# A change to a kernel

A Trainium2 kernel in raw Bass. Each change is traced through the code before it is run; then its result is given, and at the end why.

## The inputs

From the reference program:

~~~python
D_MODEL = 1024
BATCH = 1
SEQ = 512
DEPTH = 2
DEC_BATCH = 8
DEC_SEQ = 8
PAST_LEN = 512
PAGE_SIZE = 128
N_MIXERS = 2
N_NSA_LAYERS = (DEPTH + 1) // 2
N_GDN_LAYERS = DEPTH // 2
NSA_HEAD_DIM = 64
NSA_HEADS = D_MODEL // NSA_HEAD_DIM
NSA_KV_GROUPS = 4
NSA_Q_WIDTH = NSA_HEADS * NSA_HEAD_DIM
NSA_KV_WIDTH = NSA_KV_GROUPS * NSA_HEAD_DIM
NSA_N_KV = 6
NSA_CACHED = 4
NSA_IN = NSA_Q_WIDTH + NSA_N_KV * NSA_KV_WIDTH + 3 * NSA_HEADS
CMP_BLOCK = 32
CMP_STRIDE = 16
SEL_BLOCK = 64
SEL_TOP_N = 8
WINDOW = 512
NSA_Q_BLOCK = 64
FORCE_BONUS = 1e4
REL_BUCKETS = 32
REL_MAX_DIST = 128
GDN_HEAD_K = 128
GDN_HEAD_V = 128
GDN_QK_HEADS = D_MODEL // GDN_HEAD_K
GDN_V_HEADS = 2 * GDN_QK_HEADS
GDN_QK_W = GDN_QK_HEADS * GDN_HEAD_K
GDN_V_W = GDN_V_HEADS * GDN_HEAD_V
GDN_CONV = 4
GDN_CONV_CH = 2 * GDN_QK_W + GDN_V_W
GDN_IN = GDN_CONV_CH + GDN_V_W + 2 * GDN_V_HEADS
GDN_CHUNK = 64
FFN_HIDDEN = 4 * D_MODEL
RMS_EPS = 1e-6
NEG_INF = -1e30
~~~

The reference program's inputs, by name, type and shape:

~~~text
x_prompt: float32 [1, 512, 1024]
x_sample: float32 [8, 8, 1024]
cache_kv: float32 [1, 40, 128, 4, 4, 64]
cache_win: float32 [1, 8, 512, 2, 4, 64]
state_ssm: float32 [1, 8, 16, 128, 128]
state_conv: float32 [1, 8, 3, 4096]
page_table: int32 [8, 4]
rel_bias: float32 [32, 16]
norm_mix: float32 [2, 1024]
norm_ffn: float32 [2, 1024]
norm_final: float32 [1024]
nsa_w_in: float32 [1, 1024, 2608]
nsa_w_out: float32 [1, 1024, 1024]
nsa_cmp_w1: float32 [1, 2, 32, 64, 64]
nsa_cmp_w2: float32 [1, 2, 64, 64]
nsa_cmp_pe: float32 [1, 2, 32, 64]
gdn_w_in: float32 [1, 1024, 6176]
gdn_conv_w: float32 [1, 4, 4096]
gdn_a_log: float32 [1, 16]
gdn_dt_bias: float32 [1, 16]
gdn_norm_w: float32 [1, 128]
gdn_w_out: float32 [1, 2048, 1024]
ffn_w1: float32 [2, 1024, 4096]
ffn_w2: float32 [2, 4096, 1024]
~~~

## The kernel

This version passes the check below. Parts that the changes do not touch are left out, as marked.

~~~python
from contextlib import ExitStack
import numpy as np
import concourse.bass as bass
from concourse import mybir
F32 = mybir.dt.float32
I32 = mybir.dt.int32
ALU = mybir.AluOpType
ACT = mybir.ActivationFunctionType
AX = mybir.AxisListType.X
D = 1024
KD = D // 128
TP = 512
# ... lines 13 to 27 left out
SLOTS = 4
# ... lines 29 to 86 left out
def release_semaphores(S, keep=()):
    kept = S.dense[keep].semaphores() if keep else []
    gone = [s for s in S.held if not any(s is k for k in kept)]
    S.nc.clear_and_free_semaphores(gone)
    S.nc.all_engine_barrier(sem_only=True)
    S.held = kept
def keep_busy(S, times, bank, at=0):
    n = (512 - at) // 32
    for _ in range(times):
        S.nc.tensor.matmul(S.ps[:, bank, at:at + 32 * n], S.ones[:], S.ones[:, 0:32].unsqueeze(1).broadcast_to([128, n, 32]),
                           start=True, stop=True, skip_group_check=True)
class Dense:
    def __init__(self, S, name, weights, kslots):
        self.weights = S.dram[weights]
        self.kslots, self.groups = kslots, self.weights.shape[0] // kslots
        self.prefetched = False
        self.units = kslots * self.groups
        self.loaded = [S.sem(f"{name}_w{i}_loaded") for i in range(SLOTS)]
        self.product = S.sem(f"{name}_product")
        self.bank_free = S.sem(f"{name}_bank_free")
        self.wait_step = S.sem(f"{name}_sp_step")
# ... lines 108 to 111 left out
class DenseStages(dict):
    def __init__(self, S, kslots):
        self.S, self.kslots = S, kslots
# ... lines 115 to 120 left out
def dense_prefetch(sp, S, nxt, prev=None):
    for u in range(SLOTS):
        if prev is not None:
            v = prev.units - SLOTS + (u - prev.units) % SLOTS
            sp.wait_ge(prev.product, 2 * (v // prev.kslots + 1))
        sp.dma_start(S.ring[:, u], nxt.weights[u]).then_inc(nxt.loaded[u], 16)
    nxt.prefetched = True
def dense_loads(sp, S, d):
# ... lines 129 to 142 left out
    if iters > 1:
        per = 2 * d.body_groups()
        with sp.Fori(1, iters) as it:
            for v in range(body):
                prev = v - SLOTS
# ... lines 148 to 151 left out
def dense_products(pe, S, d, moving, scaled=None, between=None):
# ... lines 153 to 155 left out
    def group(it, g):
        for ks in range(d.kslots):
# ... lines 158 to 164 left out
            for m in range(2):
# ... lines 166 to 168 left out
                for k in range(KD):
# ... lines 170 to 173 left out
                    first, last = ks == 0 and k == 0, ks == d.kslots - 1 and k == KD - 1
# ... lines 175 to 183 left out
        for it in range(iters):
# ... lines 185 to 195 left out
def dense_chunks(eng, S, d, emit, after=None, ready=None):
# ... lines 197 to 199 left out
    if after is None:
        eng.sem_inc(d.bank_free, 4)
    if ready is not None:
        eng.wait_ge(*ready)
    def body(it, groups):
        for g in range(groups):
            for m in range(2):
                eng.wait_ge(made, it * (2 * gb) + 2 * g + m + 1 + base)
# ... lines 208 to 219 left out
class Norm:
    def __init__(self, S, name, index):
        self.index = index
        self.squared = S.sem(f"{name}_squared")
        self.summed = S.sem(f"{name}_summed")
        self.mean = S.sem(f"{name}_mean")
        self.root = S.sem(f"{name}_root")
        self.scaled = S.sem(f"{name}_scaled")
def norm_scalar(act, S, n, arrived=None):
    for k in range(KD):
        if arrived is not None:
            act.wait_ge(arrived[k], 16)
        S.nc.scalar.activation(S.xn[:, k], S.x[:, k], ACT.Square).then_inc(n.squared, 1)
# ... lines 233 to 241 left out
def norm_vector(dve, S, n, between=None):
    v = S.nc.vector
    dve.wait_ge(n.summed, 1)
    v.tensor_scalar(S.rstd[:, 1].rearrange("p (h t) -> p h t", h=2), S.pairs[:, 0], 1.0 / D, EPS, ALU.mult, ALU.add).then_inc(n.mean, 1)
# ... lines 246 to 253 left out
class Setup:
    def __init__(self, S, sb):
        self.table, self.line = sb("table", [64, 16]), sb("line", [16, LREV])
        self.line_sel = sb("line_sel", [64, LREV])
        self.ones_set, self.table_set, self.table_zero = S.sem("ones_set"), S.sem("table_set"), S.sem("table_zero")
        self.x_in = [S.sem(f"x{k}_in") for k in range(KD)]
        self.norm_in, self.line_in, self.const_in = S.sem("norm_in"), S.sem("line_in"), S.sem("const_in")
        self.line_mm, self.line_sb = S.sem("line_mm"), S.sem("line_sb")
        self.line_out, self.bias_in = S.sem("line_out"), S.sem("bias_in")
        S.pages_in = S.sem("pages_in")
        self.squared, self.added, self.summed = S.sem("x_squared"), S.sem("x_added"), S.sem("x_summed")
        self.weighted = S.sem("x_weighted")
        self.mean, self.root, self.rstd = S.sem("x_mean"), S.sem("x_root"), S.sem("x_rstd")
# ... lines 267 to 322 left out
def setup_vector(dve, S, u, bank_free):
    v = S.nc.vector
    dve.wait_ge(u.norm_in, 16)
    for k in range(KD):
        dve.wait_ge(u.x_in[k], 16)
        v.tensor_scalar(S.xn[:, k], S.x[:, k], S.normw[:, k:k + 1], None, ALU.mult).then_inc(u.weighted, 1)
# ... lines 329 to 342 left out
def nsa_in_stage(S):
# ... lines 344 to 358 left out
    prompt_in, product, bias_set = sem("cmp_prompt_in"), sem("cmp_product"), sem("cmp_bias_set")
    other_half, added, silu_done = sem("cmp_other_half"), sem("cmp_added"), sem("cmp_silu_done")
    second_mm, stored = sem("cmp_second_mm"), sem("cmp_stored")
    with ExitStack() as ctx:
# ... lines 363 to 384 left out
        block = ctx.enter_context(nc.Block(no_gpsimd_drain=True))
# ... lines 386 to 592 left out
def prompt_attention_stage(S):
    nc = S.nc
    NJ = PT * 4
    with ExitStack() as ctx:
# ... lines 597 to 619 left out
        S.keys_in, S.rows_in, S.blocks_in = ([sem(f"da_{k}_in{b}") for b in range(KV_BUFFERS)] for k in ("keys", "rows", "blocks"))
        block = ctx.enter_context(nc.Block(no_gpsimd_drain=True))
# ... lines 622 to 812 left out
        def _(dve):
# ... lines 814 to 891 left out
            def out_copy(m):
                dve.wait_ge(pv, 2 * m + 2)
                dve.wait_ge(cpv, m + 1)
                v.tensor_copy(S.xn[:, m, 0:TP], S.ps[:, OB + m % 2, :]).then_inc(o_out, 1)
# ... lines 896 to 924 left out
def decode_attention_stage(S):
    nc = S.nc
    WINDOWS = [(0, 1), (1, 1), (0, 0), (1, 0)] + [(n, br) for n in range(2, NSEQ) for br in (1, 0)]
    NW = len(WINDOWS)
    last = {n: max(w for w in range(NW) if WINDOWS[w][0] == n) for n in range(NSEQ)}
    with ExitStack() as ctx:
        sb = lambda name, shape: ctx.enter_context(nc.sbuf_tensor(name, shape, F32))
# ... lines 932 to 957 left out
        block = ctx.enter_context(nc.Block(no_gpsimd_drain=True))
        out_d = S.dense["nsa_out"]
        @block.sync
        def _(sp):
            for n in range(1, NSEQ):
                if n >= KV_BUFFERS:
                    sp.wait_ge(pv, last[n - KV_BUFFERS] + 1)
                kv_load(sp, S, n)
            sp.wait_ge(pv, last[4] + 1)
            sp.dma_start(S.x[:].rearrange("p k t -> p (k t)"), S.x_dram[:]).then_inc(x_back, 16)
            for n, slots in ((5, (2, 3)), (6, (0, 1))):
                sp.wait_ge(pv, last[n] + 1)
# ... lines 970 to 974 left out
        def _(pool):
# ... lines 976 to 990 left out
            def selection(n):
                if n >= 2:
                    pool.wait_ge(cached, WINDOWS.index((n - 2, 0)) + 1)
# ... lines 994 to 1006 left out
        def _(pe):
# ... lines 1008 to 1094 left out
            for w in range(2, NW + 5):
# ... lines 1096 to 1103 left out
                for n in range(NSEQ):
                    if last[n] + 4 == w:
# ... lines 1106 to 1108 left out
        def _(act):
# ... lines 1110 to 1127 left out
            def out_copy(n):
                act.wait_ge(o_turned, n + 1)
                for half in range(2):
                    p = slice(64 * half, 64 * half + 64)
                    a_.activation(
                        S.xn[p, :, n * TD + TP:n * TD + TP + TD].rearrange("p (k h) t -> p k h t", k=2),
# ... lines 1134 to 1140 left out
            for w in range(2, NW + 5):
# ... lines 1142 to 1145 left out
                for n in range(NSEQ):
                    if last[n] + 4 == w:
                        out_copy(n)
        @block.vector
        def _(dve):
# ... lines 1151 to 1171 left out
            def combine(n):
                bank = S.ps[:, OB + n % 2, :]
                dve.wait_ge(pv, last[n] + 1)
# ... lines 1175 to 1225 left out
            for w in range(2, NW + 4):
                if w < NW:
                    scores(w)
                for n in range(NSEQ):
                    if last[n] + 3 == w:
# ... lines 1231 to 1238 left out
class Seven:
    def __init__(self, S, name):
        self.weights = S.dram["w_" + name]
        self.units = self.weights.shape[0]
        self.prefetched = False
        self.loaded = [S.sem(f"{name}_w{i}_loaded") for i in range(SLOTS)]
        self.product = S.sem(f"{name}_product")
    def semaphores(self):
        return [*self.loaded, self.product]
# ... lines 1248 to 1253 stand in the diff
        for i in range(8):
            blocks.append(Block7("up", part, i, [u]))
            u += 1
        for i in range(4):
            blocks.append(Block7("down", part, i, [u, u + 1]))
            u += 2
    return blocks
ON_VECTOR = 6
class Final:
    STARTS, WIDTHS = (0, 128, 256, 384, 448), (128, 128, 128, 64, 128)
    def __init__(self, S, x_sum, prod):
        sums = x_sum[:].rearrange("p a b t -> p (a b t)").rearrange("p (k t) -> p k t", t=T)
        self.sq = [sums[:, k] for k in range(6)] + [prod[:, 0, k] for k in range(2)]
        self.diag = prod[:, 1].rearrange("p a t -> p (a t)")[:, 0:640].rearrange("p (c t) -> p c t", c=5)
        self.columns = lambda kind: S.rstd[:, 1, 5 * kind:5 * kind + 5]
        flat = S.ps[:].rearrange("p b c -> p (b c)")
        self.sum = lambda c: flat[:, 384 * c:384 * c + 1]
        self.sums = flat[:, 0:1920].rearrange("p (c t) -> p c t", c=5)[:, :, 0]
        self.rows = S.pairs[:, 1]
        sem = lambda name: S.sem(f"final_{name}")
        self.squared, self.added, self.weighted = sem("squared"), sem("added"), sem("weighted")
        self.summed, self.mean, self.root, self.rstd = sem("summed"), sem("mean"), sem("root"), sem("rstd")
        self.diagonal, self.spread, self.copied = sem("diagonal"), sem("spread"), sem("copied")
        self.halves = sem("halves")
        self.scaled, self.scaled_last, self.out = sem("scaled"), sem("scaled_last"), sem("y_out")
def final_weight(S, k):
    return S.normw[:, 4 * KD + k:4 * KD + k + 1]
def final_squares(act, S, f, pair, done):
    act.wait_ge(*done)
    for k in (2 * pair, 2 * pair + 1):
        S.nc.scalar.activation(f.sq[k], S.x[:, k], ACT.Square).then_inc(f.squared, 1)
        S.nc.scalar.activation(S.xn[:, k], S.x[:, k], ACT.Copy, scale=final_weight(S, k)).then_inc(f.weighted, 1)
# ... lines 1286 to 1293 left out
def final_scalar(act, S, f, c21, c12):
    a_ = S.nc.scalar
    act.wait_ge(c21, 24)
    a_.activation(f.sq[7], S.x[:, 7], ACT.Square).then_inc(f.squared, 1)
    a_.activation(f.sq[6][:, 0:HT], S.x[:, 6, 0:HT], ACT.Square).then_inc(f.squared, 1)
    a_.activation(S.xn[:, 7], S.x[:, 7], ACT.Copy, scale=final_weight(S, 7)).then_inc(f.weighted, 1)
    a_.activation(S.xn[:, 6, 0:HT], S.x[:, 6, 0:HT], ACT.Copy, scale=final_weight(S, 6)).then_inc(f.weighted, 1)
    act.wait_ge(c12, 24)
    a_.activation(f.sq[6][:, HT:T], S.x[:, 6, HT:T], ACT.Square).then_inc(f.squared, 1)
    a_.activation(S.xn[:, 6, HT:T], S.x[:, 6, HT:T], ACT.Copy, scale=final_weight(S, 6)).then_inc(f.weighted, 1)
# ... lines 1304 to 1307 left out
    for k in range(ON_VECTOR, KD):
        act.wait_ge(f.scaled_last, k - ON_VECTOR + 1)
        act.dma_start(S.out["y"][:, k, :], S.xn[:, k]).then_inc(f.out, 16)
def final_tensor(pe, S, f, c12):
    nc = S.nc
    pe.wait_ge(c12, 23)
# ... lines 1314 to 1335 left out
def final_vector(dve, S, f):
# ... lines 1337 to 1349 left out
    for k in range(ON_VECTOR):
        v.tensor_tensor(S.xn[:, k], S.xn[:, k], S.rstd[:, 0], ALU.mult).then_inc(f.scaled, 1)
def final_gpsimd(pool, S, f):
# ... lines 1353 to 1357 left out
    for k in range(ON_VECTOR, KD):
        S.nc.gpsimd.tensor_tensor(S.xn[:, k], S.xn[:, k], S.rstd[:, 0], ALU.mult).then_inc(f.scaled_last, 1)
def final_stores(sp, S, f):
    for k in range(ON_VECTOR):
# ... lines 1362 to 1368 stand in the diff
    blocks = mlp_blocks()
    ups = [n for n, k in enumerate(blocks) if k.kind == "up"]
    downs = [n for n, k in enumerate(blocks) if k.kind == "down"]
    up_no, down_no = {n: i for i, n in enumerate(ups)}, {n: i for i, n in enumerate(downs)}
    last_block = {u: n for n, k in enumerate(blocks) for u in k.units}
    ups_to = lambda n: sum(1 for m in ups if m <= n)
    downs_to = lambda n: sum(1 for m in downs if m <= n)
    with ExitStack() as ctx:
        sb = lambda name, shape: ctx.enter_context(nc.sbuf_tensor(f"{name}{layer}", shape, F32))
# ... lines 1378 to 1382 left out
        xq = S.xn[:].rearrange("p (a m) (h t) -> p a (m h) t", m=2, h=2)
# ... lines 1384 to 1386 left out
        squared, sq_added, mean_mm, mean, root, rstd = (sem(k) for k in ("squared", "sq_added", "mean_mm", "mean", "root", "rstd"))
        w_summed, p1_read, u2_set, u3_set = sem("w_summed"), sem("p1_read"), sem("u2_set"), sem("u3_set")
        c11_up, c11_down, c22, c21, c12 = sem("c11_up"), sem("c11_down"), sem("c22"), sem("c21"), sem("c12")
# ... lines 1390 to 1396 stand in the diff
                     5: wsum[:, slot, 0], 6: wsum[:, slot, 1], 3: wsum[:, slot, 2]}[p]
            return where[:, 128 * k:128 * k + 128]
        def moving(kind, p, pair):
# ... lines 1400 to 1406 left out
        def _(sp):
# ... lines 1408 to 1412 left out
            if nxt is not None:
                for u in range(SLOTS):
                    sp.wait_ge(d.product, 7 * (last_block[d.units - SLOTS + u] + 1))
                    sp.dma_start(S.ring[:, u], nxt.weights[u]).then_inc(nxt.loaded[u], 16)
                nxt.prefetched = True
# ... lines 1418 to 1420 left out
        def _(pe):
            for n, blk in enumerate(blocks):
                base = 4 * (n % 2)
                for unit in blk.units:
                    pe.wait_ge(d.loaded[unit % SLOTS], 16 * (unit // SLOTS + 1))
# ... lines 1426 to 1431 stand in the diff
                        elif p == 1:
                            pe.wait_ge(c11_down, downs_to(n - 2))
                        elif p == 5:
                            pe.wait_ge(c12, n - 1)
                        elif p == 6:
                            pe.wait_ge(u3_set, n - 1)
                        elif p == 4:
                            pe.wait_ge(c21, n - 1)
# ... lines 1440 to 1443 left out
                    elif p == 3:
                        pe.wait_ge(c22, n + 1)
# ... lines 1446 to 1451 stand in the diff
                    if n == 0 and p == 2:
                        pe.wait_ge(weighted_odd, 4)
                    if n == 1 and p == 6:
                        pe.wait_ge(mean, 2)
                    for pair in range(begin, end):
                        if n == 0 and p == 1:
                            pe.wait_ge(weighted, pair + 1)
                        if blk.kind == "down" and blk.index == 0:
                            pe.wait_ge(hidden, 5 * (8 * blk.part + pair) + HIDDEN[p])
                        mm = nc.tensor.matmul(S.ps[:, base + BANK[p], 0:HT], stationary(p, blk.units[pair // 4], pair % 4),
                                              moving(blk.kind, p, pair), start=pair == 0 and p in OPENS,
                                              stop=pair == pairs - 1, skip_group_check=True)
                    if end == pairs:
# ... lines 1465 to 1470 stand in the diff
                    mm.then_inc(mean_mm, 1)
            if final:
                final_tensor(pe, S, final, c12)
            else:
                pe.wait_ge(c11_down, len(downs) - 1)
# ... lines 1476 to 1484 stand in the diff
                base = 4 * (n % 2)
                if n == 1:
# ... lines 1487 to 1489 left out
                if n >= 2:
                    act.wait_ge(u3_set, n - 1)
# ... lines 1492 to 1498 left out
                if final and n > tail:
                    act.wait_ge(hidden, 5 * len(ups))
                    final_squares(act, S, final, n - tail - 1, (c12, n))
            if final:
                final_scalar(act, S, final, c21, c12)
        @block.gpsimd
        def _(pool):
            g = nc.gpsimd
            def sum_weights(unit):
# ... lines 1508 to 1510 left out
                g.tensor_tensor(quad[:, slot, 2], quad[:, slot, 0], quad[:, slot, 2], ALU.subtract).then_inc(w_summed, 1)
                pool.wait_ge(w_summed, 4 * unit + 1)
# ... lines 1513 to 1518 stand in the diff
                if k > 1:
                    pool.wait_ge(sq_added, k - 1)
                g.tensor_tensor(sq[:, 0], sq[:, 0], sq[:, k], ALU.add).then_inc(sq_added, 1)
            for n, blk in enumerate(blocks):
                if n + 1 < len(blocks):
                    for unit in blocks[n + 1].units:
# ... lines 1525 to 1527 left out
                if blk.kind == "up":
# ... lines 1529 to 1531 left out
                    pool.wait_ge(c12, n + 1)
# ... lines 1533 to 1535 left out
                else:
                    i, m = down_no[n], 2 * blk.index
# ... lines 1538 to 1540 left out
                    pool.wait_ge(u3_set, n + 1)
                    pool.wait_ge(c22, n + 1)
                    x2 = S.x[:, m + 1].rearrange("p (h t) -> p h t", h=2)
                    g.tensor_tensor(x2, x2, u3[:, n % 2:n % 2 + 1, :].broadcast_to([128, 2, HT]), ALU.add).then_inc(x_added, 1)
            if final:
                final_gpsimd(pool, S, final)
# ... lines 1547 to 1556 stand in the diff
            v.tensor_tensor(x_sum[:, 1], xq[:, :, 3], x_sum[:, 0], ALU.subtract).then_inc(x_summed, 1)
            v.tensor_tensor(xq[:, :, 1], xq[:, :, 3], xq[:, :, 1], ALU.subtract).then_inc(x_summed, 1)
            dve.wait_ge(x_summed, 2)
# ... lines 1560 to 1575 left out
            for n, blk in enumerate(blocks):
                a, b, c, e = (S.ps[:, 4 * (n % 2) + k, 0:HT] for k in range(4))
                up = blk.kind == "up"
                steps = STEP if up or blk.index else FIRST_DOWN_STEP
                after = lambda p: dve.wait_ge(d.product, 7 * n + steps[p])
                i = up_no[n] if up else down_no[n]
                m = 2 * blk.index
                if not up:
                    after(5)
                    x22 = S.x[:, m + 1, HT:T]
                    v.tensor_tensor(x22, x22, c, ALU.add).then_inc(c22, 1)
# ... lines 1587 to 1599 left out
                v.tensor_tensor(u3[:, n % 2], p1[:, n % 2], b, ALU.add).then_inc(u3_set, 1)
                if up:
                    dve.wait_ge(u3_set, n + 1)
                    v.tensor_tensor(prod[:, i % 2, 1, HT:T], u3[:, n % 2], c, ALU.add).then_inc(c22, 1)
                    after(4)
                    v.tensor_tensor(prod[:, i % 2, 1, 0:HT], u3[:, n % 2], e, ALU.add).then_inc(c21, 1)
# ... lines 1606 to 1609 left out
                    v.tensor_tensor(prod[:, i % 2, 0, HT:T], u2[:, n % 2], c, ALU.add).then_inc(c12, 1)
# ... lines 1611 to 1618 left out
                else:
# ... lines 1620 to 1622 left out
                    v.tensor_tensor(x21, x21, e, ALU.add).then_inc(c21, 1)
                    if final and n == len(blocks) - 1:
                        final_half(dve, S, final)
                    after(3)
                    x12 = S.x[:, m, HT:T]
                    v.tensor_tensor(x12, x12, c, ALU.add).then_inc(c12, 1)
# ... lines 1629 to 1635 stand in the diff
    per = pairs // 4
    blocks = [range(per * i, per * i + per) for i in range(4)]
    block_of = lambda unit: unit // per
    with ExitStack() as ctx:
        sb = lambda k, shape: ctx.enter_context(nc.sbuf_tensor(f"{name}_{k}", shape, F32))
        last_sum = sb("last_sum", [128, pairs, HT])
        first_sums = sb("first_sums", [128, 2, pairs, HT])[:] if room is None else room
        sums = [first_sums[:, 0], first_sums[:, 1], last_sum[:]]
        wsum = sb("wsum", [128, SLOTS, 3, 512])
        p1, u2, u3 = sb("p1", [128, 2, HT]), sb("u2", [128, 2, HT]), sb("u3", [128, 2, HT])
        quad = S.ring[:].rearrange("p s (q c) -> p s q c", q=4)
        by_pair = [a.rearrange("p (g e) t -> p g e t", g=q.shape[1]) for a in sums]
# ... lines 1648 to 1654 stand in the diff
                     5: wsum[:, slot, 0], 6: wsum[:, slot, 1], 3: wsum[:, slot, 2]}[p]
            return where[:, 128 * k:128 * k + 128]
# ... lines 1657 to 1663 left out
        def _(sp):
            if not d.prefetched:
                dense_prefetch(sp, S, d)
            if back is not None:
                sp.wait_ge(*back)
# ... lines 1669 to 1672 left out
            for u in range(SLOTS):
                sp.wait_ge(d.product, 7 * (block_of(d.units - SLOTS + u) + 1))
                sp.dma_start(S.ring[:, u], nxt.weights[u]).then_inc(nxt.loaded[u], 16)
            nxt.prefetched = True
        @block.tensor
        def _(pe):
            for n, units in enumerate(blocks):
# ... lines 1680 to 1682 left out
                for p in order(n):
                    if n >= 2:
                        if p == 1:
                            pe.wait_ge(c11, n - 1)
                        elif p == 5:
                            pe.wait_ge(c12, n - 1)
                        elif p == 6:
                            pe.wait_ge(u3_set, n - 1)
                        elif p == 4:
                            pe.wait_ge(c21, n - 1)
# ... lines 1693 to 1696 left out
                    elif p == 3:
                        pe.wait_ge(c22, n + 1)
# ... lines 1699 to 1702 left out
                    for pair in range(pairs):
                        mm = nc.tensor.matmul(S.ps[:, base + BANK[p], 0:HT], stationary(p, units[pair // 4], pair % 4),
                                              moving(p, pair), start=pair == 0 and p in OPENS, stop=pair == pairs - 1,
                                              skip_group_check=True)
                    mm.then_inc(d.product, 1)
            pe.wait_ge(c11, 3)
            keep_busy(S, 2, 0)
        @block.scalar
        def _(act):
            for n in range(4):
                act.wait_ge(d.product, 7 * n + 1)
                if n >= 2:
                    act.wait_ge(u3_set, n - 1)
                nc.scalar.activation(p1[:, n % 2], S.ps[:, 4 * (n % 2), 0:HT], ACT.Copy).then_inc(p1_read, 1)
        @block.gpsimd
        def _(pool):
            g = nc.gpsimd
            def sum_weights(n):
                slots = [unit % SLOTS for unit in blocks[n]]
                for unit in blocks[n]:
# ... lines 1723 to 1737 left out
            if back is not None:
                pool.wait_ge(x_back, 16)
            for n in range(4):
# ... lines 1741 to 1745 left out
                pool.wait_ge(u3_set, n + 1)
                pool.wait_ge(c22, n + 1)
# ... lines 1748 to 1750 left out
        def _(dve):
# ... lines 1752 to 1758 left out
            if back is not None:
                dve.wait_ge(x_back, 16)
            for n in range(4):
                a, b, c, e = (S.ps[:, 4 * (n % 2) + k, 0:HT] for k in range(4))
                after = lambda p: dve.wait_ge(d.product, 7 * n + order(n).index(p) + 1)
# ... lines 1764 to 1766 left out
                v.tensor_tensor(x22, x22, c, ALU.add).then_inc(c22, 1)
# ... lines 1768 to 1774 left out
                v.tensor_tensor(x11, x11, a, ALU.add).then_inc(c11, 1)
                after(7)
                v.tensor_tensor(u3[:, n % 2], p1[:, n % 2], b, ALU.add).then_inc(u3_set, 1)
# ... lines 1778 to 1780 left out
                v.tensor_tensor(x21, x21, e, ALU.add).then_inc(c21, 1)
                after(3)
# ... lines 1783 to 1788 stand in the diff
    z = S.dense["gdn_z"]
    sem = lambda name: S.sem(f"gi_{name}")
# ... lines 1791 to 1798 left out
    with ExitStack() as ctx:
        sb = lambda name, shape: ctx.enter_context(nc.sbuf_tensor(f"gi_{name}", shape, F32))
# ... lines 1801 to 1818 left out
        xq = S.xn[:].rearrange("p (a m) (h t) -> p a (m h) t", m=2, h=2)
# ... lines 1820 to 1825 left out
        u2_set, u3_set, c11, c22, c21, c12 = (sem(k) for k in ("u2_set", "u3_set", "c11", "c22", "c21", "c12"))
# ... lines 1827 to 1833 left out
        block = ctx.enter_context(nc.Block(no_gpsimd_drain=True))
# ... lines 1835 to 1849 left out
        def _(sp):
# ... lines 1851 to 1859 left out
            def conv_out(hg, first, last, blocks_done):
                sp.wait_ge(last_set, 2 * blocks_done)
                rows, at = S.out["conv"][hg][:, first:last], slice(8 * hg + first, 8 * hg + last)
# ... lines 1863 to 1885 left out
        def _(pe):
            def after_block(n):
                b, e_ = (S.ps[:, 4 * ((n + 1) % 2) + k, :] for k in (1, 3))
                if n >= 1:
                    pe.wait_ge(u3_set, min(n, NB))
                    pe.wait_ge(c21, min(n, NB))
# ... lines 1892 to 1897 left out
                if n == GATE_MM:
                    pe.wait_ge(loaded, 96)
                    for out, half in halves_of:
                        for k in range(KD):
                            mm = nc.tensor.matmul(out[0:2 * GV, 0:HT], abw[:, k, :], S.xn[:, k, half * HT:half * HT + HT],
# ... lines 1903 to 1950 left out
            for n in range(NB):
                base = 4 * (n % 2)
                pe.wait_ge(d.loaded[n % SLOTS], 16 * (n // SLOTS + 1))
                for p in PRODUCTS:
                    if n >= 2:
                        if p == 1:
                            pe.wait_ge(c11, n - 1)
                        elif p == 5:
                            pe.wait_ge(c12, n - 1)
                        elif p == 6:
                            pe.wait_ge(u3_set, n - 1)
                        elif p == 4:
                            pe.wait_ge(c21, n - 1)
# ... lines 1964 to 1986 left out
            pe.wait_ge(u3_set, NB)
            pe.wait_ge(c21, NB)
            unit_sums(14)
            pe.wait_ge(c11, NB - 1)
            pe.wait_ge(c12, NB - 1)
            unit_sums(15)
            pe.wait_ge(c12, NB)
            keep_busy(S, 8, 6)
        @block.scalar
        def _(act):
            a_ = nc.scalar
            for k in range(1, KD, 2):
                a_.activation(S.xn[:, k], S.x[:, k], ACT.Copy, scale=S.normw[:, 2 * KD + k:2 * KD + k + 1]).then_inc(weighted_odd, 1)
# ... lines 2000 to 2015 left out
            def unit_square(e):
# ... lines 2017 to 2025 left out
                n, m = ORDER.index((c // 8, c % 8 // 2)), c % 2
# ... lines 2027 to 2035 left out
            for n in range(NB + 4):
# ... lines 2037 to 2044 left out
                if n < NB:
                    act.wait_ge(d.product, 7 * n + STEP[1])
                    if n:
                        act.wait_ge(u3_set, n)
# ... lines 2049 to 2060 left out
                if n < NB:
                    act.wait_ge(d.product, 7 * n + STEP[5])
                    if n:
                        act.wait_ge(c22, n)
# ... lines 2065 to 2087 left out
                if n < NB:
# ... lines 2089 to 2091 left out
                    a_.activation(prod[:, 0, 0:HT], S.ps[:, base, 0:HT], ACT.Copy).then_inc(c11, 1)
# ... lines 2093 to 2100 left out
        def _(pool):
# ... lines 2102 to 2114 left out
            def normalise(n):
# ... lines 2116 to 2131 left out
                pool.wait_ge(c11, n + 1)
                pool.wait_ge(c12, n + 1)
# ... lines 2134 to 2158 left out
            for k in range(4):
                g.tensor_tensor(S.xn[:, k], S.xn[:, k], S.rstd[:, 1], ALU.mult).then_inc(xn_scaled, 1)
        @block.vector
        def _(dve):
            v = nc.vector
            for k in range(0, KD, 2):
                v.tensor_scalar(S.xn[:, k], S.x[:, k], S.normw[:, 2 * KD + k:2 * KD + k + 1], None, ALU.mult).then_inc(weighted, 1)
# ... lines 2166 to 2199 left out
            for n in range(NB + 4):
# ... lines 2201 to 2246 left out
                if n < NB:
                    dve.wait_ge(p1_read, n + 1)
                    dve.wait_ge(p6_read, n + 1)
                    if n:
                        dve.wait_ge(c12, n)
# ... lines 2252 to 2254 left out
                if n < NB:
                    after(7)
                    if n:
                        dve.wait_ge(c21, n)
                    v.tensor_tensor(u3[:], p1[:], b, ALU.add).then_inc(u3_set, 1)
                    dve.wait_ge(u3_set, n + 1)
# ... lines 2261 to 2263 left out
                    v.tensor_tensor(prod[:, 1, HT:T], u3[:], p5[:], ALU.add).then_inc(c22, 1)
                    after(4)
                    v.tensor_tensor(prod[:, 1, 0:HT], u3[:], e_, ALU.add).then_inc(c21, 1)
                    after(3)
                    dve.wait_ge(u2_set, n + 1)
                    v.tensor_tensor(prod[:, 0, HT:T], u2[:], c, ALU.add).then_inc(c12, 1)
# ... lines 2270 to 2284 left out
class Counted:
    def __init__(self, S, name, steps):
        self.order = {e: {step: i + 1 for i, step in enumerate(names)} for e, names in steps.items()}
        self.sem = {e: S.sem(f"{name}_{e}") for e in steps}
# ... lines 2289 to 2302 left out
def wait_step(eng, c, e, job, step=None):
    n = len(c.order[e])
    k = 0 if step is None else c.order[e][step]
    eng.wait_ge(c.sem[e], job * n + (n + k))
# ... lines 2307 to 2316 left out
def gdn_stage(S):
    nc = S.nc
    zd, out_d = S.dense["gdn_z"], S.dense["gdn_out"]
    with ExitStack() as ctx:
# ... lines 2321 to 2339 left out
        NQ = Counted(S, "gdn_norm_seq", NORM_STEPS)
# ... lines 2341 to 2344 left out
        S.seq_stored = (seq_out, 64)
# ... lines 2346 to 2348 left out
        block = ctx.enter_context(nc.Block(no_gpsimd_drain=True))
# ... lines 2350 to 2369 left out
        def _(sp):
            for hg in range(4):
# ... lines 2372 to 2376 left out
                for u in (2 * hg, 2 * hg + 1):
# ... lines 2378 to 2380 left out
                    nxt = zd if u + SLOTS < 8 else out_d
                    unit = u + SLOTS if u + SLOTS < 8 else u - SLOTS
                    sp.dma_start(S.ring[:, u % SLOTS], nxt.weights[unit]).then_inc(nxt.loaded[u % SLOTS], 16)
# ... lines 2384 to 2388 left out
        def _(pool):
            g = nc.gpsimd
            def g_rows(c, b, i, job, hg, pr):
                rows = rows_of(c)
                prev, pj = before(b, hg, pr)
                wait_step(pool, prev, "pe", pj, "value" if prev is Q else "kcum")
# ... lines 2395 to 2398 left out
            def pairs(c, b, job):
# ... lines 2400 to 2444 left out
            for c in (*C, Q):
                pool.sem_inc(c.sem["pool"], len(c.order["pool"]))
# ... lines 2447 to 2449 left out
            for hg in range(4):
                qkv = S.gq[:, 8 * hg:8 * hg + 8]
                for pr in range(3):
# ... lines 2453 to 2461 left out
                    if hg == 0 and pr < 2:
                        for k in range(4 + 2 * pr, 6 + 2 * pr):
                            g.tensor_tensor(S.xn[:, k], S.xn[:, k], S.rstd[:, 1], ALU.mult).then_inc(xn_ready, 1)
# ... lines 2465 to 2477 left out
        def _(pe):
            ident = S.c("ident")
            def tile_products(c, b, i, job, hg, pr, qkv):
# ... lines 2481 to 2483 left out
                prev, pj = before(b, hg, pr)
                if pr:
                    wait_step(pe, prev, "vec", pj, "u")
# ... lines 2487 to 2495 left out
                if pr:
                    wait_step(pe, prev, "vec", pj, "state3")
# ... lines 2498 to 2504 left out
            def tile_front(c, b, i, job, hg, pr, qkv):
                rows, blocks = rows_of(c), blocks_of(c)
# ... lines 2507 to 2511 left out
                prev, pj = before(b, hg, pr)
# ... lines 2513 to 2516 left out
                wait_step(pe, prev, "act", pj, "kcum")
# ... lines 2518 to 2630 left out
            for c in (*C, Q, *N, NQ):
                pe.sem_inc(c.sem["pe"], len(c.order["pe"]))
            pe.sem_inc(zm_used, 2)
            pe.sem_inc(ue_used, 2)
            def z_products(hg):
                for c in range(4):
                    n = 4 * hg + c
                    unit, pair = n // 2, 3 - c % 2
                    for k in range(KD):
# ... lines 2640 to 2649 left out
                        for half in range(2):
                            mm = nc.tensor.matmul(S.pairs[:, pair, half, :],
                                                  S.ring[:, unit % SLOTS, k * 256 + (c % 2) * 128:k * 256 + (c % 2) * 128 + 128],
                                                  S.xn[:, k, half * HT:half * HT + HT], start=k == 0, stop=k == KD - 1)
# ... lines 2654 to 2732 left out
        def _(act):
            a_ = nc.scalar
            def tile_front(c, b, i, job, hg, pr):
                rows = rows_of(c)
                B, w = buf[b], 4 * rows
                prev, pj = before(b, hg, pr)
                wait_step(act, c, "pe", job, "vturn")
                wait_step(act, prev, "pe", pj, "value")
# ... lines 2741 to 2745 left out
                wait_step(act, prev, "pe", pj, "out")
# ... lines 2747 to 2792 left out
            for c in (*C, Q, *N, NQ):
                act.sem_inc(c.sem["act"], len(c.order["act"]))
            def silu_z(hg, c):
# ... lines 2796 to 2801 left out
                a_.activation(halves(zs[:, c]), S.pairs[:, 3 - c % 2], ACT.Silu).then_inc(z_out, 1)
# ... lines 2803 to 2841 left out
        def _(dve):
            v = nc.vector
            def pair_weights(c, b, i, job, hg, pr):
                rows = rows_of(c)
                prev, pj = before(b, hg, pr)
                wait_step(dve, c, "pe", job, "kk")
                wait_step(dve, prev, "pe", pj)
# ... lines 2849 to 2854 left out
            def front(c, b, i, job, hg, pr):
                rows = rows_of(c)
                B = buf[b]
                prev, pj = before(b, hg, pr)
                wait_step(dve, c, "act", job, "decay")
                wait_step(dve, c, "pe", job, "kk")
                wait_step(dve, prev, "pe", pj, "value")
# ... lines 2862 to 2865 left out
            def query_key(c, b, job, hg, pr):
                rows = rows_of(c)
                pairs = lambda x: x.rearrange("p (a e t) -> p a e t", a=2, e=2)
                prev, pj = before(b, hg, pr)
                if prev is not Q:
                    wait_step(dve, prev, "pe", pj, "out")
# ... lines 2872 to 2874 left out
                done(v.tensor_tensor(pairs(flat(B_(b, "qk"), rows)), qk, pairs(flat(B_(b, "u"), rows)), ALU.mult), c, "vec")
# ... lines 2876 to 2937 left out
            for c in (*C, Q, *N, NQ):
                dve.sem_inc(c.sem["vec"], len(c.order["vec"]))
            for hg in range(4):
                for pr in range(3):
# ... lines 2942 to 2962 left out
                    if (hg, pr) in LATE_AT:
                        unit_length(16 - LATE + LATE_AT.index((hg, pr)))
# ... lines 2965 to 2983 left out
                last = norm_sum(NQ, 0, 3) if hg == 3 else iter(())
                for _ in range(2):
                    next(last, None)
                for j in range(4):
# ... lines 2988 to 2990 left out
                    for h in range(2):
                        dve.wait_ge(seq_mm, hg * 8 + 2 * j + h + 1)
                        part = seq_state[:, j, 4 * h:4 * h + 4, :]
                        v.tensor_tensor(part, part, S.ps[:, 2 * h, :].rearrange("p (n v) -> p n v", n=4),
# ... lines 2995 to 3004 stand in the diff
    with ExitStack() as ctx:
        S.held = []
        S.sem = lambda name: new_semaphore(S, name)
        sb = lambda name, shape, dt=F32: ctx.enter_context(nc.sbuf_tensor(name, shape, dt))
        S.ps = ctx.enter_context(nc.psum_tensor("ps", [128, 8, 512], F32))
        S.pairs = S.ps[:].rearrange("p (a b) c -> p a b c", b=2)[:, :, :, 0:HT]
        S.x = sb("x", [128, KD, T])
        S.xn = sb("xn", [128, KD, T])
        S.ring = sb("ring", [128, SLOTS, 8 * 256])
        S.rstd = sb("rstd", [128, 2, T])
        S.ones = sb("ones", [128, 128])
        S.eps = sb("eps", [128, 1])
        S.cst = sb("cst", [128, dram["cst"].shape[1]])
        S.c = lambda name: S.cst[:, CCOL[name][0]:CCOL[name][1]]
        S.normw = sb("normw", [128, 5 * KD])
        S.near_dram = nc.dram_tensor("near_scratch", [H * 128, NEAR], F32)
        S.rows_dram = nc.dram_tensor("rows_scratch", [H * TD, ROW + 1], F32)
        S.gate_dram = nc.dram_tensor("gate_scratch", [TS, 3 * H], F32)
        S.x_dram = nc.dram_tensor("x_scratch", [128, KD * T], F32)
        S.dense = DenseStages(S, {"nsa_in": 1, "gdn_z": 1})
        with ExitStack() as nsa:
            sbn = lambda name, shape, dt=F32: nsa.enter_context(nc.sbuf_tensor(name, shape, dt))
# ... lines 3027 to 3036 left out
            nsa_in_stage(S)
            prompt_attention_stage(S)
# ... lines 3039 to 3047 stand in the diff
            with ExitStack() as gates:
                sbt = lambda name, shape: gates.enter_context(nc.sbuf_tensor(name, shape, F32))
                S.gdec, S.beta, S.upto, S.rest, S.pairw = (sbt(f"gdn_{k}_tok", [128, PT + 1, GV])
                                                           for k in ("g", "beta", "upto", "rest", "pair"))
                S.total, S.total_seq = sbt("gdn_total", [128, PT, GV]), sbt("gdn_total_seq", [128, NSEQ, GV])
                S.gnormw = sbt("gdn_gnormw", [128, 1])
# ... lines 3054 to 3062 stand in the diff
                                .reshape(kslots * (n // 256), 128, 2048))
def quadrants(w):
# ... lines 3065 to 3165 left out
~~~

## The check

Each version is built for the chip and then run in the instruction-level simulator with its race detector on. The run must end, and the outputs must be finite and agree with the reference within bounds. A version can fail by a data race, a semaphore race, a deadlock, NaN or inf, wrong values, a read of memory that it has not written, or a refusal by the build. The simulator fills memory that was never written with NaN and refuses most reads of bytes that still belong to an earlier tile.

## Change 1, to the kernel above

~~~diff
--- before.py
+++ after.py
@@ -1248,6 +1248,20 @@
 class Block7:
     def __init__(self, kind, part, index, units):
         self.kind, self.part, self.index, self.units = kind, part, index, units
+class Ended:
+    def __init__(self, product, c11, c22, c21, c12, u3_set, blocks=4):
+        self.product, self.blocks = product, blocks
+        self.read = {1: c11, 5: c12, 6: u3_set, 4: c21}
+        self.c22, self.c21, self.c12 = c22, c21, c12
+    def products_done(self, eng):
+        eng.wait_ge(self.product, 7 * self.blocks)
+    def bank_read(self, pe, p, n):
+        if p in self.read:
+            pe.wait_ge(self.read[p], self.blocks - 1 + n)
+    def chunk_added(self, eng, k):
+        eng.wait_ge(self.c21 if k % 2 else self.c12, k // 2 + 1)
+    def all_added(self, eng):
+        eng.wait_ge(self.c12, self.blocks)
 def mlp_blocks():
     blocks, u = [], 0
     for part in range(2):
@@ -1362,7 +1376,7 @@
         sp.wait_ge(f.scaled, k + 1)
         sp.dma_start(S.out["y"][:, k, :], S.xn[:, k]).then_inc(f.out, 16)
     sp.wait_ge(f.out, 16 * KD)
-def mlp_stage(S, layer, index, nxt):
+def mlp_stage(S, layer, index, nxt, block, prev, xn_free):
     nc = S.nc
     d = S.dense[f"mlp{layer}"]
     sem = lambda name: S.sem(f"mlp{layer}_{name}")
@@ -1390,7 +1404,6 @@
         normal, hidden, x_added = sem("normal"), sem("hidden"), sem("x_added")
         final = Final(S, x_sum, prod) if nxt is None else None
         tail = len(blocks) - 4
-        block = ctx.enter_context(nc.Block(no_gpsimd_drain=True))
         def stationary(p, unit, k):
             slot = unit % SLOTS
             where = {1: quad[:, slot, 0], 2: quad[:, slot, 1], 7: quad[:, slot, 2], 4: quad[:, slot, 3],
@@ -1426,6 +1439,8 @@
                 pairs = 4 * len(blk.units)
                 opening = blk.kind == "down" and blk.index == 0
                 for p, begin, end in FIRST_DOWN_RUNS if opening else [(p, 0, pairs) for p in PRODUCTS]:
+                    if n < 2:
+                        prev.bank_read(pe, p, n)
                     if n >= 2 and begin == 0:
                         if p == 1 and up_no.get(n - 2) is not None:
                             pe.wait_ge(c11_up, ups_to(n - 2))
@@ -1446,6 +1461,7 @@
                     if p in SUMMED:
                         pe.wait_ge(w_summed, 4 * blk.units[-1] + SUMMED[p])
                     if n == 0 and p in (1, 5):
+                        prev.bank_read(pe, 1, 1)
                         keep_busy(S, 2, 4, HT)
                     if n == 0 and p in X_SUMMED:
                         pe.wait_ge(x_summed, X_SUMMED[p])
@@ -1465,6 +1481,7 @@
                         mm.then_inc(d.product, 1)
                 if n == 0:
                     pe.wait_ge(sq_added, KD - 1)
+                    prev.all_added(pe)
                     for half in range(2):
                         mm = nc.tensor.matmul(S.ps[:, 5 + 2 * half, 0:HT], S.ones[:], sq[:, 0, half * HT:half * HT + HT],
                                               start=True, stop=True)
@@ -1476,9 +1493,13 @@
                 keep_busy(S, 2, 0)
         @block.scalar
         def _(act):
+            act.wait_ge(*xn_free)
             for k in range(1, KD, 2):
+                prev.chunk_added(act, k)
                 nc.scalar.activation(S.xn[:, k], S.x[:, k], ACT.Copy,
                                      scale=S.normw[:, index * KD + k:index * KD + k + 1]).then_inc(weighted_odd, 1)
+            prev.products_done(act)
+            prev.all_added(act)
             for k in range(KD):
                 nc.scalar.activation(sq[:, k], S.x[:, k], ACT.Square).then_inc(squared, 1)
             for n, blk in enumerate(blocks):
@@ -1513,6 +1534,7 @@
                 g.tensor_tensor(wsum[:, slot, 1], wsum[:, slot, 0], quad[:, slot, 0], ALU.subtract).then_inc(w_summed, 1)
                 pool.wait_ge(w_summed, 4 * unit + 3)
                 g.tensor_tensor(wsum[:, slot, 2], quad[:, slot, 1], wsum[:, slot, 1], ALU.subtract).then_inc(w_summed, 1)
+            prev.products_done(pool)
             sum_weights(0)
             for k in range(1, KD):
                 pool.wait_ge(squared, k + 1)
@@ -1547,10 +1569,13 @@
         @block.vector
         def _(dve):
             v = nc.vector
+            dve.wait_ge(*xn_free)
             for k in range(0, KD, 2):
+                prev.chunk_added(dve, k)
                 v.tensor_scalar(S.xn[:, k], S.x[:, k], S.normw[:, index * KD + k:index * KD + k + 1], None,
                                 ALU.mult).then_inc(weighted, 1)
             dve.wait_ge(weighted, 4)
+            prev.products_done(dve)
             v.tensor_tensor(x_sum[:, 0], xq[:, :, 1], xq[:, :, 0], ALU.subtract).then_inc(x_summed, 1)
             dve.wait_ge(weighted_odd, 4)
             dve.wait_ge(x_summed, 1)
@@ -1629,7 +1654,7 @@
             dve.wait_ge(c12, len(blocks))
             if final:
                 final_vector(dve, S, final)
-def add_seven_stage(S, name, pairs, q, nxt, room=None, back=None):
+def add_seven_stage(S, name, pairs, q, nxt, room=None, back=None, block=None):
     nc = S.nc
     d = S.dense[name]
     sem = lambda k: S.sem(f"{name}_{k}")
@@ -1648,7 +1673,6 @@
         summed, w_summed, p1_read, u2_set, u3_set = (sem(k) for k in ("summed", "w_summed", "p1_read", "u2_set", "u3_set"))
         c11, c22, c21, c12, x_added, x_back = (sem(k) for k in ("c11", "c22", "c21", "c12", "x_added", "x_back"))
         order = lambda n: PRODUCTS if n else (1, 2, 5, 6, 7, 4, 3)
-        block = ctx.enter_context(nc.Block(no_gpsimd_drain=True))
         def stationary(p, unit, k):
             slot = unit % SLOTS
             where = {1: quad[:, slot, 0], 2: quad[:, slot, 1], 7: quad[:, slot, 2], 4: quad[:, slot, 3],
@@ -1783,6 +1807,7 @@
                 x12 = S.x[:, m, HT:T]
                 v.tensor_tensor(x12, x12, c, ALU.add).then_inc(c12, 1)
             dve.wait_ge(c12, 4)
+        return Ended(d.product, c11, c22, c21, c12, u3_set), (d.product, 21 + order(3).index(6) + 1)
 def gdn_in_stage(S):
     nc = S.nc
     d = S.dense["gdn_in"]
@@ -2995,10 +3020,10 @@
                                         ALU.add).then_inc(seq_add, 1)
                 for _ in last:
                     pass
-def gdn_out_stage(S):
+def gdn_out_stage(S, block):
     q = S.gq[:].rearrange("p (g e m) (h t) -> p g e (m h) t", g=4, m=2, h=2)[:, :, 2:4]
-    add_seven_stage(S, "gdn_out", 8, q, S.dense["mlp1"],
-                    back=S.seq_stored, room=S.xn[:].rearrange("p (s a) (h t) -> p s (a h) t", s=2, h=2))
+    return add_seven_stage(S, "gdn_out", 8, q, S.dense["mlp1"], block=block,
+                           back=S.seq_stored, room=S.xn[:].rearrange("p (s a) (h t) -> p s (a h) t", s=2, h=2))
 def build(nc, dram, out):
     S = Tiles()
     S.nc, S.dram, S.out = nc, dram, out
@@ -3039,9 +3064,11 @@
             decode_attention_stage(S)
         release_semaphores(S, "nsa_out")
         q = S.xn[:].rearrange("p (g a m) (h t) -> p g a (m h) t", g=1, m=2, h=2)
-        add_seven_stage(S, "nsa_out", 4, q, S.dense["mlp0"])
-        mlp_stage(S, 0, 1, S.dense["gdn_in"])
+        with nc.Block(no_gpsimd_drain=True) as block:
+            ended, _ = add_seven_stage(S, "nsa_out", 4, q, S.dense["mlp0"], block=block)
+            mlp_stage(S, 0, 1, S.dense["gdn_in"], block, ended, (ended.product, 28))
         release_semaphores(S, "gdn_in")
+        last = ctx.enter_context(ExitStack())
         with ExitStack() as gdn:
             sbg = lambda name, shape: gdn.enter_context(nc.sbuf_tensor(name, shape, F32))
             S.gq = sbg("gdn_qkv", [128, 32, T])
@@ -3054,9 +3081,9 @@
                 S.shared = sbt("gdn_shared", [128, SHARED])
                 gdn_in_stage(S)
                 gdn_stage(S)
-            gdn_out_stage(S)
-        release_semaphores(S, "mlp1")
-        mlp_stage(S, 1, 3, None)
+            block = last.enter_context(nc.Block(no_gpsimd_drain=True))
+            ended, sums_read = gdn_out_stage(S, block)
+        mlp_stage(S, 1, 3, None, block, ended, sums_read)
 def units(w, kslots):
     k, n = w.shape
     return np.ascontiguousarray(w.reshape(kslots, 8, 128, n // 256, 256).transpose(3, 0, 2, 1, 4)
~~~

### Trace

1. Hunks in order.
- `Ended` is new: it keeps `product`, `c11`, `c22`, `c21`, `c12`, `u3_set` of the add stage.
- `mlp_stage` gains `block, prev, xn_free` and loses its own `nc.Block`.
- PE: `prev.bank_read(pe, p, n)` for n < 2, `bank_read(pe, 1, 1)` before `keep_busy` on bank 4, `all_added` before the mean matmuls on banks 5 and 7.
- ACT: waits before the odd `S.xn` chunks and before `sq`. Pool: `products_done` before `sum_weights(0)`. DVE: waits before the even chunks and before `x_sum`.
- `add_seven_stage` takes `block` and returns an `Ended` and a pair; `gdn_out_stage` forwards both.
- `build`: one block holds nsa_out and mlp0, another gdn_out and mlp1; `release_semaphores(S, "mlp1")` goes.

2. What the removed boundary ordered: PSUM banks, `S.x`, `S.xn`, the ring, and the freed SBUF of the add stage (`last_sum`, `first_sums`, `wsum`, `p1`, `u2`, `u3`, and `S.gq` in the second case), which the mlp's tensors may reuse. Each needs a semaphore now.

3. PSUM, n = 0. Base 0 was last used by add block 2. Product 1 waits `c11 >= 4 - 1 + 0 = 3`, product 5 `c12 >= 3`, product 6 `u3_set >= 3`, product 4 `c21 >= 3`. Each counter rises once per add block, so 3 covers blocks 0, 1, 2. These four names are the same ones the add stage's PE uses for bank reuse (`pe.wait_ge(c11, n - 1)` and so on). n = 1: base 4, block 3, and all four waits are for 4. The counts match the two-bank-set alternation.

4. Do products 2, 3 and 7 lack a wait? They accumulate into a bank that 1, 5 or 6 opened earlier on PE; `bank_read` does nothing for p outside `read`. Matmuls complete in program order, and the opener has already been held. Nothing is open there.

5. `keep_busy(S, 2, 4, HT)` at n = 0 writes bank 4 columns from HT on, with `start=True`. Bank 4 is block 3's bank a. `prev.bank_read(pe, 1, 1)` waits `c11 >= 4`. ACT also reads that bank into `p1`. Is ACT's read finished by then? The DVE lines between c22 and c11 are left out (1768 to 1774); the same c11 wait guards the bank's reopening inside the add stage, so c11 carries both readers there. The add stage's last `keep_busy(S, 2, 0)` waits `c11 >= 3` for bank 0, and mlp product 1 follows it on PE.

6. Mean matmuls write banks 5 and 7 after `prev.all_added(pe)`, c12 >= 4. In block 3 DVE's order is c22, c11, u3_set (bank 5), c21 (bank 7), c12 (bank 6). DVE is strict FIFO and each increment fires on completion, so c12 = 4 puts both reads behind it. Later n = 1, p = 6 still waits `mean >= 2`.

7. `S.x` reads. Block n of the add stage finishes chunks m = 2n and m + 1. Chunk 1: `c21 >= 1`; chunk 3: 2; chunk 7: 4. Chunk 0: `c12 >= 1`; chunk 6: 4. For an odd chunk, is the right half (x22) also final? Its writers are DVE's c22 add and the pool's u3 add over both halves. The pool waits `c22 >= n + 1`, and DVE's x21 add rewrites bytes the pool wrote. The wait between them stands in left-out lines 1778 to 1780, which the change leaves alone. If x21's add follows `x_added`, c21 covers the pool's whole instruction. For an even chunk, x11 comes earlier on DVE and x12 carries c12. ACT's squares wait `all_added` for every chunk.

8. `S.xn` writes, first case. The add stage's moving operand q is `S.xn`. Both writers wait `(ended.product, 28)`: 4 blocks times 7 products, all matmuls complete. Engines that formed the sums from q finished before the PE could use the sums. The pool and DVE sums are thereby behind 28 also.

9. `S.xn` writes, second case. Here q is in `S.gq` and `room` is in `S.xn`, holding `first_sums`, i.e. `sums[0]` and `sums[1]`. The wait is 21 + order(3).index(6) + 1, through product 6 of block 3. Which products read them? `moving` is left out in the add stage. The weight side gives 5 as the first sum, 6 as the second; in the mlp `x_sum[:, 0]` = xq1 - xq0, `x_sum[:, 1]` = xq3 - `x_sum[:, 0]`, and the third difference goes in place. That makes the first two sums the operands of 5 and 6, with the separate `last_sum` for a later one. Product 5 precedes 6 in the first-block order shown; PRODUCTS itself is left out. No printed line contradicts the count.

10. Reused SBUF, DVE. `x_sum` is written after `products_done` (28) and after DVE itself passed `dve.wait_ge(c12, 4)`. Old PE operands, including `S.gq`, are behind 28. Old `u2`/`u3` reads by the pool are behind the x_added ordering of step 7. Old `wsum` is behind w_summed, PE, product.

11. Reused SBUF, pool. New `wsum` could land on old `p1`, read by DVE for u3. The pool passed `pool.wait_ge(u3_set, n + 1)` with n = 3, so that read is over. The ring slot 0 data: SP loaded mlp unit 0 only after `d.product` reached the count of the slot's last block, so the in-place write of `quad` meets no old reader.

12. Reused SBUF, ACT. `sq` is written after 28 and c12 >= 4, so it lies behind PE, DVE and the pool's adds. The new `p1` is written only after a new product, which needed `weighted`, hence chunk 6's c12 >= 4.

13. Circular waits? The new waits name only add-stage counters, produced by instructions ahead on DVE and PE queues. DVE's c11, c21, c12 need add-stage work only: products, ACT's `p1` copies, pool adds and, with `back`, the `x_back` load. PE then waits for `weighted`, which needs product 28, already issued earlier on PE. The pool's `sum_weights(0)` needs 28 and the prefetched load. No cycle.

14. Semaphores. Without the second release, gdn's and mlp1's are held together; the Trainium skill gives 256 per core. The gdn total is partly left out, so it cannot be formed. None is reused after a missing clear, because without that release gdn's stay held. The mlp1 `loaded` counters were already kept across the old release, so 16 per first load still holds.

15. Scopes. `last` is opened before `gdn`, so the block outlives the gdn tensors and ends before `S.ps` goes. Each engine gets two functions in one block, add stage then mlp; whether the builder objects is not visible in the printed lines. No new operand appears, and `return` inside the `with` reads names already bound.

16. Weighing. Every bank, chunk and freed region has a wait with the right count. The riskiest access is the early `S.xn` write in mlp1 over `first_sums`, closed by `(d.product, 21 + order(3).index(6) + 1)`. Remaining doubts are the unseen `moving` mapping, the semaphore total and the doubled block functions. The forecast is a pass.

Verdict before the run: it passes the check (chance of passing: 82 in 100).

### Result

The version passed the check. It also gave the right result on a Trainium2 chip.

## Why change 1 passed

A near version failed with a semaphore race:

~~~text
SemaphoreRace: Pool (I-17870) clears semaphore 185:gdn_seq_out from 64 to 0 but is not ordered after these increments of it, which may then land after it:
  SP (I-11245) (incremented it to 64)
~~~

From that version to this one (the hunks that bear on the fault; 3 others are left out):

~~~diff
--- before.py
+++ after.py
@@ -1249,4 +1249,18 @@
     def __init__(self, kind, part, index, units):
         self.kind, self.part, self.index, self.units = kind, part, index, units
+class Ended:
+    def __init__(self, product, c11, c22, c21, c12, u3_set, blocks=4):
+        self.product, self.blocks = product, blocks
+        self.read = {1: c11, 5: c12, 6: u3_set, 4: c21}
+        self.c22, self.c21, self.c12 = c22, c21, c12
+    def products_done(self, eng):
+        eng.wait_ge(self.product, 7 * self.blocks)
+    def bank_read(self, pe, p, n):
+        if p in self.read:
+            pe.wait_ge(self.read[p], self.blocks - 1 + n)
+    def chunk_added(self, eng, k):
+        eng.wait_ge(self.c21 if k % 2 else self.c12, k // 2 + 1)
+    def all_added(self, eng):
+        eng.wait_ge(self.c12, self.blocks)
 def mlp_blocks():
     blocks, u = [], 0
@@ -1427,4 +1440,6 @@
                 opening = blk.kind == "down" and blk.index == 0
                 for p, begin, end in FIRST_DOWN_RUNS if opening else [(p, 0, pairs) for p in PRODUCTS]:
+                    if n < 2:
+                        prev.bank_read(pe, p, n)
                     if n >= 2 and begin == 0:
                         if p == 1 and up_no.get(n - 2) is not None:
@@ -1447,4 +1462,5 @@
                         pe.wait_ge(w_summed, 4 * blk.units[-1] + SUMMED[p])
                     if n == 0 and p in (1, 5):
+                        prev.bank_read(pe, 1, 1)
                         keep_busy(S, 2, 4, HT)
                     if n == 0 and p in X_SUMMED:
@@ -1466,4 +1482,5 @@
                 if n == 0:
                     pe.wait_ge(sq_added, KD - 1)
+                    prev.all_added(pe)
                     for half in range(2):
                         mm = nc.tensor.matmul(S.ps[:, 5 + 2 * half, 0:HT], S.ones[:], sq[:, 0, half * HT:half * HT + HT],
@@ -1477,7 +1494,11 @@
         @block.scalar
         def _(act):
+            act.wait_ge(*xn_free)
             for k in range(1, KD, 2):
+                prev.chunk_added(act, k)
                 nc.scalar.activation(S.xn[:, k], S.x[:, k], ACT.Copy,
                                      scale=S.normw[:, index * KD + k:index * KD + k + 1]).then_inc(weighted_odd, 1)
+            prev.products_done(act)
+            prev.all_added(act)
             for k in range(KD):
                 nc.scalar.activation(sq[:, k], S.x[:, k], ACT.Square).then_inc(squared, 1)
@@ -1514,4 +1535,5 @@
                 pool.wait_ge(w_summed, 4 * unit + 3)
                 g.tensor_tensor(wsum[:, slot, 2], quad[:, slot, 1], wsum[:, slot, 1], ALU.subtract).then_inc(w_summed, 1)
+            prev.products_done(pool)
             sum_weights(0)
             for k in range(1, KD):
@@ -1548,8 +1570,11 @@
         def _(dve):
             v = nc.vector
+            dve.wait_ge(*xn_free)
             for k in range(0, KD, 2):
+                prev.chunk_added(dve, k)
                 v.tensor_scalar(S.xn[:, k], S.x[:, k], S.normw[:, index * KD + k:index * KD + k + 1], None,
                                 ALU.mult).then_inc(weighted, 1)
             dve.wait_ge(weighted, 4)
+            prev.products_done(dve)
             v.tensor_tensor(x_sum[:, 0], xq[:, :, 1], xq[:, :, 0], ALU.subtract).then_inc(x_summed, 1)
             dve.wait_ge(weighted_odd, 4)
@@ -1784,4 +1808,5 @@
                 v.tensor_tensor(x12, x12, c, ALU.add).then_inc(c12, 1)
             dve.wait_ge(c12, 4)
+        return Ended(d.product, c11, c22, c21, c12, u3_set), (d.product, 21 + order(3).index(6) + 1)
 def gdn_in_stage(S):
     nc = S.nc
@@ -2998,6 +3023,6 @@
 def gdn_out_stage(S, block):
     q = S.gq[:].rearrange("p (g e m) (h t) -> p g e (m h) t", g=4, m=2, h=2)[:, :, 2:4]
-    add_seven_stage(S, "gdn_out", 8, q, S.dense["mlp1"],
-                    block=block, back=S.seq_stored, room=S.xn[:].rearrange("p (s a) (h t) -> p s (a h) t", s=2, h=2))
+    return add_seven_stage(S, "gdn_out", 8, q, S.dense["mlp1"], block=block,
+                           back=S.seq_stored, room=S.xn[:].rearrange("p (s a) (h t) -> p s (a h) t", s=2, h=2))
 def build(nc, dram, out):
     S = Tiles()
@@ -3040,6 +3065,7 @@
         release_semaphores(S, "nsa_out")
         q = S.xn[:].rearrange("p (g a m) (h t) -> p g a (m h) t", g=1, m=2, h=2)
-        add_seven_stage(S, "nsa_out", 4, q, S.dense["mlp0"])
-        mlp_stage(S, 0, 1, S.dense["gdn_in"])
+        with nc.Block(no_gpsimd_drain=True) as block:
+            ended, _ = add_seven_stage(S, "nsa_out", 4, q, S.dense["mlp0"], block=block)
+            mlp_stage(S, 0, 1, S.dense["gdn_in"], block, ended, (ended.product, 28))
         release_semaphores(S, "gdn_in")
         last = ctx.enter_context(ExitStack())
@@ -3056,8 +3082,7 @@
                 gdn_in_stage(S)
                 gdn_stage(S)
-            release_semaphores(S, "gdn_out")
             block = last.enter_context(nc.Block(no_gpsimd_drain=True))
-            gdn_out_stage(S, block)
-        mlp_stage(S, 1, 3, None, block)
+            ended, sums_read = gdn_out_stage(S, block)
+        mlp_stage(S, 1, 3, None, block, ended, sums_read)
 def units(w, kslots):
     k, n = w.shape
~~~

The change drops the barrier between each add stage and its mlp, so the order must come from waits. The tightest place is mlp1's early write of `S.xn`, which holds the add stage's `room`. `act.wait_ge(*xn_free)` and `dve.wait_ge(*xn_free)` hold it until product 6 of block 3. For PSUM, `self.blocks - 1 + n` gives 3 for base 0 and 4 for base 4. For `S.x`, `k // 2 + 1` matches one add block per chunk pair. These rules come from the code.

The near version failed elsewhere. It called `release_semaphores(S, "gdn_out")` right after `gdn_stage(S)`, so Pool cleared `gdn_seq_out` at 64 while the last SP store's increment was not ordered before the clear. That semaphore is `S.seq_stored = (seq_out, 64)`, and its wait, `sp.wait_ge(*back)`, comes only in `gdn_out_stage`. This version makes no release there. The kernel before the change cleared only after `gdn_out_stage`, hence after that wait. The message shows the rule: a clear must be ordered after every earlier increment of that semaphore. The near version also lacked the `Ended` waits; its message does not name them, so that run does not show what their absence would do.

The trace in hindsight. Steps 3, 5, 6, 8 and 9 decided the forecast, with the wait values 3, 4 and 28 recounted correctly. Step 14 notes the missing release but never follows `gdn_seq_out`, the semaphore whose clear failed in the near version. Steps 5, 7 and 10 rested on left-out waits, step 9 on the left-out `moving` and `PRODUCTS`. The pass settles in the checker that the semaphores suffice, that two functions per engine in one block are accepted, and that the product-6 count guards `room`. On the chip the result was right, which does not by itself prove every order.

To carry over. When a stage boundary is merged away, match each reused bank, buffer and chunk to a wait with its count, and check that any semaphore clear left or moved comes after the wait for that semaphore's last DMA increment.
